# A change to a kernel

A Trainium2 kernel in Tile. Each change is traced through the code before it is run; then its result is given, and at the end why.

## The inputs

From the reference program:

~~~python
D_MODEL = 1024
BATCH = 1
SEQ = 1024
DEPTH = 2
GRID_W = 64
CTX_LEN = 256
EPS = 1e-6
POOL_GROUPS = 4
POOL_WINDOWS = (2, 4, 8, 16)
POOL_WIDTH = D_MODEL // 4
POOL_GROUP_DIM = POOL_WIDTH // POOL_GROUPS
HEAD_DIM = 128
N_Q_HEADS = (D_MODEL - POOL_WIDTH) // HEAD_DIM
N_KV_HEADS = 2
ATT_WIDTH = N_Q_HEADS * HEAD_DIM
KV_WIDTH = N_KV_HEADS * HEAD_DIM
Q_BLOCK = 128
ROPE_THETA = 10000.0
ROPE_FREQS = HEAD_DIM // 4
EVEN_SPLITS = (POOL_WIDTH, 2 * POOL_WIDTH, 2 * POOL_WIDTH + ATT_WIDTH,
               2 * POOL_WIDTH + ATT_WIDTH + KV_WIDTH, 2 * POOL_WIDTH + ATT_WIDTH + 2 * KV_WIDTH)
EVEN_IN = 2 * POOL_WIDTH + 2 * ATT_WIDTH + 2 * KV_WIDTH
EVEN_MIX = POOL_WIDTH + ATT_WIDTH
HY_ORDER = 2
HY_WIDTH = 3 * D_MODEL // 4
HY_EMB = 33
HY_BANDS = (HY_EMB - 1) // 2
HY_HIDDEN = 64
HY_DECAY_TARGET = 1e-2
HY_FAST_DECAY = 0.3
HY_SLOW_DECAY = 1.5
FN_WIDTH = D_MODEL - HY_WIDTH
ODD_IN = (HY_ORDER + 2) * HY_WIDTH + 2 * FN_WIDTH
ODD_MIX = HY_WIDTH + FN_WIDTH
def setup_inputs(seed=0):
    out = dict(first_inputs(seed))
    for name, value in second_inputs(seed + 1).items():
        if name != "x":
            out[name + "_2"] = value
    return out
def setup_inputs(seed=0):
    import zlib
    import numpy as np
    out = dict(_drawn_inputs(seed))
    spreads = {}
    factors = {'ctx': 8.0,
     'c_ctx': 5.512,
     'b_mod': 5.807,
     'norm_g': 2.7,
     'pool_scale': 5.599,
     'q_norm_g': 8.0,
     'k_norm_g': 8.0,
     'hy_conv_b': 8.0,
     'hy_b1': 7.104,
     'hy_b2': 5.239,
     'hy_freq': 8.0,
     'ssm_a_re_2': 200.0,
     'ssm_a_im_2': 28.344,
     'ssm_log_dt_2': 30.288,
     'ssm_b_re_2': 39.384,
     'ssm_b_im_2': 39.648,
     'ssm_c_re_2': 39.376,
     'ssm_c_im_2': 39.736}
    for name, (base, spread) in spreads.items():
        noise = np.random.default_rng([zlib.crc32(name.encode()), seed]).standard_normal(out[name].shape)
        drawn = base * np.exp(spread * noise) if base else spread * noise
        out[name] = jnp.asarray(drawn.astype(out[name].dtype))
    for name, factor in factors.items():
        out[name] = (out[name] * factor).astype(out[name].dtype)
    return out
~~~

## The kernel

This version passes the check below. Parts that the changes do not touch are left out, as marked.

~~~python
import math
from contextlib import ExitStack
import numpy as np
import concourse.bass as bass
import concourse.tile as tile
from concourse import mybir
from concourse.masks import make_identity
F32 = mybir.dt.float32
F32R = mybir.dt.float32r
AF = mybir.ActivationFunctionType
ALU = mybir.AluOpType
AX = mybir.AxisListType
PSUM = bass.MemoryType.PSUM
DRAM = bass.MemoryType.DRAM
P = 128
D = 1024
KT = D // P
L = 1024
HB = 512
CTX = 256
NT = 40
NS = 5
EPS = 1e-6
LN_EPS = 1e-5
ALPHA = 4 ** 0.25
FFN_KT = 22
FFN_CHUNKS = ((0, 6), (6, 12), (12, 17), (17, 22))
HALVES = (slice(0, HB), slice(HB, 2 * HB))
VECS = (("norm_g", 16), ("b_mod", 48), ("q_norm_g", 1), ("k_norm_g", 1), ("pool_scale", 2),
        ("hy_conv_w", 54), ("hy_conv_b", 18), ("final_g", 8), ("ssm_d_2", 8),
        ("ln_mix_g_2", 16), ("ln_mix_b_2", 16), ("ln_ffn_g_2", 16), ("ln_ffn_b_2", 16), ("cond", 16))
VOFF = {}
_o = 0
for _n, _w in VECS:
    VOFF[_n] = _o
    _o += _w
NVEC = _o
def weave(a, b, nb):
    done = 0.0
    for _ in a:
        done += nb
        while done >= 1.0:
            done -= 1.0
            if next(b, b) is b:
                break
    for _ in b:
        pass
class Core:
    def __init__(self, tc, ctx, d):
        self.tc, self.nc, self.d = tc, tc.nc, d
        nc = self.nc
        self.pool = ctx.enter_context(tc.tile_pool(name="sb", bufs=1))
        self.psum = ctx.enter_context(tc.tile_pool(name="ps", bufs=1, space=PSUM))
        self.dram = ctx.enter_context(tc.tile_pool(name="dr", bufs=1, space=DRAM))
        self.ident = self.c("ident", [P, P])
        make_identity(nc, self.ident)
        self.inv = self.c("inv", [P, 4])
        nc.gpsimd.memset(self.inv[:, 0:1], 1.0 / D)
        nc.gpsimd.memset(self.inv[:, 1:2], 1.0 / P)
        nc.gpsimd.memset(self.inv[:, 2:3], 1.0)
        nc.gpsimd.memset(self.inv[:, 3:4], 0.0)
        self.mhalf = self.c("mhalf", [P, 8])
        nc.gpsimd.memset(self.mhalf, -0.5)
        self.vec = self.c("vec", [P, NVEC])
        nc.sync.dma_start(self.vec, d["vecs"])
        self.bg = iter(())
    def tick(self, n=1):
        for _ in range(n):
            next(self.bg, None)
    def c(self, name, shape, dt=F32):
        return self.pool.tile(list(shape), dt, name=name, tag="c_" + name, bufs=1)
    def t(self, name, shape=(P, L), dt=F32):
        return self.pool.tile(list(shape), dt, name=name, tag="t", bufs=NT)
    def tr(self, name, shape=(P, L)):
        return self.t(name, shape, F32R)
    def s(self, name, shape, tag, bufs, dt=F32):
        return self.pool.tile(list(shape), dt, name=name, tag=tag, bufs=bufs)
    def scr(self, name, shape, dt=F32):
        return self.dram.tile(list(shape), dt, name=name, tag="d_" + name, bufs=1)
    def psB(self, name="pB", shape=(P, L)):
        return self.psum.tile(list(shape), F32, name=name, tag="B", bufs=2)
    def psb(self, name="pb", shape=(P, HB)):
        return self.psum.tile(list(shape), F32, name=name, tag="b", bufs=4)
    def v(self, name, i=0, n=1):
        o = VOFF[name] + i
        return self.vec[:, o:o + n]
    def weights(self, src, shape):
        nc = self.nc
        wt = self.s("wt", shape, "wt", 2)
        nc.sync.dma_start(wt, src)
        wh = self.s("wh", shape, "wh", 2, F32R)
        wl = self.s("wl", shape, "wl", 2, F32R)
        nc.scalar.copy(wh, wt)
        nc.vector.tensor_tensor(wl, wt, wh.bitcast(F32), op=ALU.subtract)
        return wh, wl
    def mm3(self, ps, lh, ll, rh, rl, first, last):
        mm = self.nc.tensor.matmul
        mm(ps, lh, rh, start=first, stop=False)
        mm(ps, lh, rl, start=False, stop=False)
        mm(ps, ll, rh, start=False, stop=last)
    def gemm(self, ps, w, acts, cols, order=None):
        wh, wl = w
        order = order or range(len(acts))
        for i, k in enumerate(order):
            h, l = acts[k]
            self.mm3(ps, wh[:, k], wl[:, k], h[:, cols], l[:, cols], i == 0, i == len(order) - 1)
    def split(self, src, h, l):
        self.nc.scalar.copy(h, src)
        self.nc.vector.tensor_tensor(l, src, h.bitcast(F32), op=ALU.subtract)
    def colsum(self, ps, acc, n, which, col0=0):
        for j in range(n):
            self.nc.tensor.matmul(ps[:, col0 + j:col0 + j + 1], acc[:, j * P:(j + 1) * P],
                                  self.inv[:, which:which + 1], start=True, stop=True)
    def rsqrt(self, var, n, eps):
        nc = self.nc
        v = self.s("rs_v", [P, 8], "rs_v", 4)
        r = self.s("rs_r", [P, 8], "rs_r", 4)
        nc.vector.tensor_scalar(v[:, :n], var, eps, None, op0=ALU.add)
        nc.gpsimd.tensor_tensor(r[:, :n], v[:, :n], self.mhalf[:, :n], op=ALU.pow)
        return r
    def bcast(self, ps, col, n):
        for j in range(n):
            self.nc.tensor.matmul(ps[:, j * P:(j + 1) * P], col[:, j:j + 1].to_broadcast([P, P]),
                                  self.ident, start=True, stop=True)
    def sq_acc(self, x, acc, first, n=HB):
        nc = self.nc
        if first:
            nc.scalar.activation(acc, x, AF.Square)
        else:
            q = self.s("sq", [P, HB], "s2", NS)
            nc.scalar.activation(q[:, :n], x, AF.Square)
            nc.vector.tensor_tensor(acc, acc, q[:, :n], op=ALU.add)
    def rms_half(self, xs, acc, hv, gain, shift, outs, n=HB):
        nc = self.nc
        m = n // P
        pc = self.psb("pc")
        self.colsum(pc, acc, m, 0)
        r = self.rsqrt(pc[:, :m], m, EPS)
        pr = self.psb("pr")
        self.bcast(pr, r, m)
        for k in range(KT):
            t = self.s("nt", [P, HB], "s2", NS)
            nc.vector.scalar_tensor_tensor(t[:, :n], xs[k][:, hv], gain[:, k:k + 1], pr[:, :n],
                                           op0=ALU.mult, op1=ALU.mult)
            h, l = outs[k]
            nc.scalar.activation(h[:, hv], t[:, :n], AF.Identity, bias=shift[:, k:k + 1])
            nc.vector.scalar_tensor_tensor(l[:, hv], t[:, :n], shift[:, k:k + 1], h[:, hv].bitcast(F32),
                                           op0=ALU.add, op1=ALU.subtract)
    def modulation0(self):
        nc, d = self.nc, self.d
        self.silu_c = self.c("silu_c", [P, 16])
        nc.scalar.activation(self.silu_c, self.v("cond", 0, 16), AF.Silu)
        mod = self.c("mod0", [P, 16, 2])
        pr = [self.psB("pmr") for _ in range(2)]
        for k in range(KT):
# ... lines 156 to 163 left out
        for c in range(2):
            nc.scalar.copy(rows[c][:2], pr[c][:2])
            for m in range(KT):
                o = 16 * c + 2 * m
                nc.tensor.matmul(pm[:, o:o + 2], rows[c][:2, m * P:(m + 1) * P], self.ident[:2, :2],
                                 start=True, stop=True)
        nc.vector.tensor_tensor(mod, pm[:, :32].rearrange("p (m c) -> p m c", c=2),
                                self.v("b_mod", 0, 16).unsqueeze(2).to_broadcast([P, 16, 2]), op=ALU.add)
        self.gain0 = self.c("gain0", [P, 2, KT])
        self.shift0 = self.c("shift0", [P, 2, KT])
        for c in range(2):
            nc.vector.scalar_tensor_tensor(self.gain0[:, c], mod[:, 8:16, c], 1.0, self.v("norm_g", 0, 8),
                                           op0=ALU.add, op1=ALU.mult)
            nc.vector.tensor_copy(self.shift0[:, c], mod[:, 0:8, c])
    def mod_cols(self, src, th, b0, out):
        nc = self.nc
        acc = self.t("macc")
        for k in range(KT):
            w = self.t("wm1")
            nc.sync.dma_start(w, src[k, th])
            c = self.silu_c[:, 2 * k:2 * k + 1]
            if k == 0:
                nc.vector.tensor_scalar(acc, w, c, None, op0=ALU.mult)
            else:
                nc.vector.scalar_tensor_tensor(acc, w, c, acc, op0=ALU.mult, op1=ALU.add)
            if k < KT - 1:
                yield
        pm = self.psb("pm1")
        self.colsum(pm, acc, 8, 2)
        nc.vector.tensor_tensor(out, pm[:, :8], self.v("b_mod", b0, 8), op=ALU.add)
        yield
    def load_consts(self):
        nc, d = self.nc, self.d
        self.rotT = self.c("rotT", [P, P])
        nc.sync.dma_start(self.rotT, d["rot_t"])
        self.poolc = self.c("poolc", [P, 34])
        nc.sync.dma_start(self.poolc, d["pool_c"])
        self.poolw = self.c("poolw", [P, 2, P])
        nc.sync.dma_start(self.poolw, d["pool_w"])
        self.hyw = self.c("hyw", [P, 3, 18])
        self.hyb = self.c("hyb", [P, 18])
        nc.vector.tensor_copy(self.hyw, self.v("hy_conv_w", 0, 54).rearrange("p (a b) -> p a b", a=3))
        nc.vector.tensor_copy(self.hyb, self.v("hy_conv_b", 0, 18))
    def panel(self, src, acts, name="pB", w=None):
        w = w or self.weights(src, [P, KT, P])
        pB = self.psB(name)
        for hv in HALVES:
            self.gemm(pB[:, hv], w, acts, hv)
        return pB
    def ev_norm(self):
        nc, d = self.nc, self.d
        self.tick(1)
        self.modulation0()
        xs = []
# ... lines 218 to 229 left out
        for k in range(KT):
            self.sq_acc(xc[k // 4][:, k % 4], cacc, k == 0, CTX)
        self.tick(5)
        hs = [(self.tr("hh"), self.tr("hl")) for _ in range(KT)]
        for hv in HALVES:
# ... lines 235 to 241 left out
    def pool_mix(self, i, pv, sg):
        nc = self.nc
        W = L + 16
# ... lines 245 to 250 left out
        add = lambda o, x, y: nc.vector.tensor_tensor(o, x, y, op=ALU.add)
# ... lines 252 to 276 left out
    def rope(self, qg, out):
        nc = self.nc
        rt = self.t("rt")
        for hv in HALVES:
            pr = self.psb("prot")
            nc.tensor.matmul(pr, self.rotT, qg[:, hv], start=True, stop=True)
            nc.vector.tensor_tensor(rt[:, hv], pr, self.rp_s[:, hv], op=ALU.mult)
        nc.vector.tensor_tensor(out, qg, self.rp_c, op=ALU.mult)
        nc.vector.tensor_tensor(out, out, rt, op=ALU.add)
    def head_scale(self, src, n, which):
        nc = self.nc
        sq = self.t("hsq")
        nc.scalar.activation(sq[:, :n], src, AF.Square)
        pc = self.psb("pcq")
        self.colsum(pc, sq, n // P, which)
        return self.rsqrt(pc[:, :n // P], n // P, EPS)
    def ev_in(self, hs, hc):
# ... lines 294 to 306 left out
        for h in range(6):
            pg = pg2[h] if h < 2 else self.panel(wsrc[14 + h], hs, "pbg")
            sg = self.t("bg")
            nc.scalar.activation(sg, pg, AF.Silu)
            nc.gpsimd.dma_start(self.bg_d[h], sg)
            self.tick(6)
        scls = []
        for h in range(6):
# ... lines 315 to 325 left out
            nc.gpsimd.dma_start(self.q_d[h, 1], ql.bitcast(F32))
            self.tick(8)
        ks = []
        kc = self.tr("kc", (P, 2, 2, CTX))
        for kv in range(2):
# ... lines 331 to 352 left out
            ks.append((kh, kl, kc[:, kv, 0], kc[:, kv, 1]))
            self.tick(8)
        vH = [self.tr("vH", (P, 4, CTX)) for _ in range(2)]
        vL = [self.tr("vL", (P, 4, CTX)) for _ in range(2)]
        vC = self.tr("vC", (P, 2, 2, CTX))
        ws = [self.weights(d["w_ev_v"][i], [P, 4, CTX]) for i in range(2)]
        for j in (4, 0, 1, 2, 3):
# ... lines 360 to 372 left out
            else:
                self.split(pv, vC[:, 0], vC[:, 1])
            self.tick(3)
        for i in range(2):
            pa = self.panel(wsrc[i], hs, "pav")
# ... lines 378 to 382 left out
    def ev_attn(self, ks, vs, scls):
# ... lines 384 to 387 left out
        def head(h):
            qh, ql = self.tr("qh"), self.tr("ql")
            nc.sync.dma_start(qh.bitcast(F32), self.q_d[h, 0])
            nc.sync.dma_start(ql.bitcast(F32), self.q_d[h, 1])
            bg = self.t("bgl")
            nc.sync.dma_start(bg, self.bg_d[h])
            heads[h] = qh, ql, scls[h], bg
        def scores(h, pr, es):
            qh, ql, scl, _ = heads[h]
# ... lines 397 to 407 left out
                st = self.s("st", [P, 8], "st", 6)
                sq = scl[:, qt:qt + 1]
                nc.vector.tensor_reduce(st[:, 1:2], pc[:, cc], axis=AX.X, op=ALU.max)
                nc.vector.tensor_reduce(st[:, 0:1], ps, axis=AX.X, op=ALU.max)
                nc.vector.tensor_scalar(st[:, 3:4], st[:, 0:1], st[:, 1:2], -1.0, op0=ALU.max, op1=ALU.mult)
                nc.vector.tensor_tensor(st[:, 3:4], st[:, 3:4], sq, op=ALU.mult)
                em = self.t("em")
                ec = self.s("ec", [P, CTX], "s1", 5)
                nc.scalar.activation(em, ps, AF.Exp, bias=st[:, 3:4], scale=sq, accum_out=st[:, 4:5])
                nc.scalar.activation(ec, pc[:, cc], AF.Exp, bias=st[:, 3:4], scale=sq, accum_out=st[:, 5:6])
                nc.vector.tensor_tensor(st[:, 6:7], st[:, 4:5], st[:, 5:6], op=ALU.add)
                nc.vector.reciprocal(st[:, 7:8], st[:, 6:7])
                nc.scalar.activation(em, em, AF.Copy, scale=st[:, 7:8])
                nc.vector.tensor_scalar(ec, ec, st[:, 7:8], None, op0=ALU.mult)
                es.append((ec, em))
                yield
        def output(h, pr, es):
            dc = slice((h // 3) * P, (h // 3 + 1) * P)
            pts = {}
            def weights_t(g):
                pt = self.psb("pt")
                for j in range(2):
                    kt = 2 * g + j
                    for i in range(2):
                        ec, em = es[i]
                        src = ec[:, kt * P:(kt + 1) * P] if kt < 2 else em[:, (kt - 2) * P:(kt - 1) * P]
                        o = (2 * j + i) * P
                        nc.tensor.transpose(pt[:, o:o + P], src, self.ident)
                pT = self.tr("pT", (P, 2, HB))
                self.split(pt, pT[:, 0], pT[:, 1])
                pts[g] = pT
            def product(g):
                pT = pts.pop(g)
                for j in range(2):
                    kt = 2 * g + j
                    if kt < 2:
                        vh, vl = vC[:, 0, kt, dc], vC[:, 1, kt, dc]
                    else:
                        tt = kt - 2
                        vh, vl = vH[tt // 4][:, tt % 4, dc], vL[tt // 4][:, tt % 4, dc]
                    c2 = slice(j * CTX, (j + 1) * CTX)
                    self.mm3(po[:, :CTX], vh, vl, pT[:, 0, c2], pT[:, 1, c2], kt == 0, kt == 9)
            weights_t(0)
            weights_t(1)
            yield
            po = self.psb("po")
            product(0)
            weights_t(2)
            yield
            product(1)
            yield
            weights_t(3)
            product(2)
            weights_t(4)
            product(3)
            yield
            product(4)
            cs = slice(pr * CTX, (pr + 1) * CTX)
            bg = heads[h][3]
            if h < 3:
                nc.vector.tensor_tensor(y[2 + h][:, cs], po[:, :CTX], bg[:, cs], op=ALU.mult)
                if pr == 3:
                    nc.gpsimd.dma_start(self.y_d[2 + h], y[2 + h])
            else:
                yo = self.s("yo", [P, CTX], "s1", 5)
                nc.vector.tensor_tensor(yo, po[:, :CTX], bg[:, cs], op=ALU.mult)
                self.split(yo, y[2 + h][0][:, cs], y[2 + h][1][:, cs])
        units = [(h, pr) for h in range(6) for pr in range(4)]
        head(0)
        es = []
        for _ in scores(*units[0], es):
            pass
        for n, (h, pr) in enumerate(units):
            if pr == 0:
                y[2 + h] = self.t("yf") if h < 3 else (self.tr("yh"), self.tr("yl"))
            if pr == 2 and h < 5:
                head(h + 1)
            nxt = []
            sc = scores(*units[n + 1], nxt) if n + 1 < len(units) else iter(())
            o = output(h, pr, es)
            next(o)
            next(sc, None)
            next(o)
            next(sc, None)
            next(o)
            next(sc, None)
            next(o)
            next(sc, None)
            next(o, None)
            es = nxt
            next(self.mod1, None)
            if n % 2:
                next(self.mod1, None)
            self.tick(1)
        for i in range(5):
            t = self.t("yr")
            nc.sync.dma_start(t, self.y_d[i])
            y[i] = self.tr("yh"), self.tr("yl")
            self.split(t, *y[i])
        return y
    def out_proj(self, wsrc, acts, evac, order=None, ticks=0):
        for hv in HALVES:
            for m in range(KT):
                w = self.weights(wsrc[m], [P, KT, P])
                pb = self.psb("pout")
                self.gemm(pb, w, acts, hv, order)
                evac(m, hv, pb)
                self.tick(ticks)
    def ev_out(self, y, x1_d):
        nc, d = self.nc, self.d
        xs = [self.t("x1") for _ in range(KT)]
        acc = self.t("acc1")
        def evac(m, hv, pb):
            xr = self.s("xr", [P, HB], "s2", NS)
            nc.gpsimd.dma_start(xr, d["x_t"][m][:, hv])
            nc.vector.scalar_tensor_tensor(xs[m][:, hv], pb, self.gate0[:, m:m + 1], xr, op0=ALU.mult, op1=ALU.add)
            nc.gpsimd.dma_start(x1_d[m][:, hv], xs[m][:, hv])
            self.sq_acc(xs[m][:, hv], acc[:, hv], m == 0)
        self.out_proj(d["w_evo"], y, evac, (5, 6, 7, 0, 1, 2, 3, 4), 1)
        return xs, acc
    def hy_filters(self):
        nc, d = self.nc, self.d
        emb = self.t("emb")
        nc.sync.dma_start(emb[:33], d["hy_emb"])
        w1 = self.s("hw1", [33, 64], "s1", 5)
        nc.sync.dma_start(w1, d["hy_w1"][0])
        w2 = self.s("hw2", [P, 64], "s1", 5)
        hv3 = self.c("hv3", [P, 3])
        for r in (slice(0, 64), slice(64, P)):
            nc.sync.dma_start(w2[r], d["hy_w2"][0])
            nc.sync.dma_start(hv3[r], d["hy_v"])
        yield
        ts, stt = nc.vector.tensor_scalar, nc.vector.scalar_tensor_tensor
        magic = 12582912.0
        c1, c2 = 6.28125, 0.0019350051879882812
        c3 = 2 * math.pi - c1 - c2
        pi = 3.1415925
        src = None
        for li in range(2):
            a, y = self.s("ha", [P, HB], "s2", NS), self.s("hn", [P, HB], "s2", NS)
            pb = self.psb("ph")
            for i, hv in enumerate(HALVES):
                r = slice(64 * i, 64 * i + 64)
                if li == 0:
                    nc.tensor.matmul(pb[r], w1, emb[:33, hv], start=True, stop=True)
                else:
                    nc.tensor.matmul(pb[r], w2[r], src[r], start=True, stop=True)
            ts(a, pb, hv3[:, li:li + 1], hv3[:, 2:3], op0=ALU.add, op1=ALU.mult)
            ts(y, a, 1.0 / (2 * math.pi), magic, op0=ALU.mult, op1=ALU.add)
            ts(y, y, magic, None, op0=ALU.subtract)
            for c in (c1, c2, c3):
                stt(a, y, -c, a, op0=ALU.mult, op1=ALU.add)
            ts(a, a, pi, -pi, op0=ALU.min, op1=ALU.max)
            src = self.s("hd", [P, HB], "s2", NS)
            nc.scalar.activation(src, a, AF.Sin)
            yield
        hl = self.tr("hsl", (P, 2, HB))
        self.split(src, hl[:, 0], hl[:, 1])
        hs = self.tr("hs", (P, 2, HB))
        for i in range(2):
            for part in range(2):
                nc.gpsimd.dma_start(hs[64 * part:64 * part + 64, i].bitcast(F32),
                                    hl[64 * i:64 * i + 64, part].bitcast(F32))
        self.hs2 = hs.rearrange("p a b -> p (a b)")
        yield
    def evac(self, pb):
        t = self.s("ev", [P, HB], "s2", NS)
        self.nc.scalar.copy(t, pb)
        return t
    def cpair(self, out, a, b, sg):
        tt = self.nc.vector.tensor_tensor
        o = out.rearrange("p x c n -> p (x c) n")
        ends, mid = o[:, 0::3], o[:, 2:0:-1]
        bs = b[:, ::-1]
        tt(ends if sg > 0 else mid, a, bs, op=ALU.subtract)
        tt(mid if sg > 0 else ends, a, bs, op=ALU.add)
    def dft8(self, x, sg, sl):
        nc = self.nc
        tt, stt = nc.vector.tensor_tensor, nc.vector.scalar_tensor_tensor
        sh = (P, 4, 2, P)
        r = math.sqrt(0.5)
        S, Dd = self.t("fS", sh), self.t("fD", sh)
        for j in range(2):
            a, b = x(j)
# ... lines 592 to 594 left out
        TU = self.t("fT", sh)
        tt(TU[:, 0:2], S[:, 0:2], S[:, 2:4], op=ALU.add)
        tt(TU[:, 2:4], S[:, 0:2], S[:, 2:4], op=ALU.subtract)
        X = self.t("fX", sh)
# ... lines 599 to 602 left out
        Q = self.s("fQ", [P, 2, 2, P], "s2", NS)
        tt(Q[:, 0], Dd[:, 1], Dd[:, 3], op=ALU.subtract)
        tt(Q[:, 1], Dd[:, 1], Dd[:, 3], op=ALU.add)
        A = self.t("fA", sh)
        self.cpair(A[:, 0:2], Dd[:, 0], Dd[:, 2], sg)
        self.cpair(A[:, 2:4], Q[:, 0], Q[:, 1], sg)
        X = self.t("fX", sh)
        stt(X[:, 0:2], A[:, 2:4], r, A[:, 0:2], op0=ALU.mult, op1=ALU.add)
        stt(X[:, 2:4], A[:, 2:4], -r, A[:, 0:2], op0=ALU.mult, op1=ALU.add)
        yield 1, X
    T2 = ((0, 4, 2, 6), (1, 7, 5, 3))
    POS = {t: 4 * i + j for i, o in enumerate(T2) for j, t in enumerate(o)}
    def dft_tables(self, names):
        for n in names:
            self.dft[n] = self.t(n, (P, 8, P))
            self.nc.sync.dma_start(self.dft[n], self.d["dft_" + n])
    def hy_prep(self):
        nc, d = self.nc, self.d
        self.khat = self.scr("khat", [3, 2, 2, 2, P, 4, 2, P])
        yield from self.hy_filters()
        self.dft = {}
        self.dft_tables(("fcos", "fnsin", "fsin"))
        for g in range(3):
            w = self.t("w3")
            nc.sync.dma_start(w[:64], d["hy_w3"][:, g])
            w3 = self.tr("w3h"), self.tr("w3l")
            self.split(w[:64], w3[0][:64], w3[1][:64])
            nc.gpsimd.dma_start(w3[0][64:].bitcast(F32), w3[0][:64].bitcast(F32))
            dec = [self.t("dec", (P, 4, CTX)) for _ in range(2)]
            for i in range(2):
                nc.sync.dma_start(dec[i], d["hy_decay"][g][:, 4 * i:4 * i + 4])
            yield
            for o in range(2):
                skip = self.s("skip", [1, CTX], "s1", 5)
                nc.sync.dma_start(skip, d["hy_skip"][:, o, g * CTX:(g + 1) * CTX])
                for ct in range(2):
                    yield from self.hy_spectrum(g, o, ct, w3, dec, skip[:, ct * P:(ct + 1) * P])
    def hy_spectrum(self, g, o, ct, w3, dec, skip):
        nc = self.nc
        v = nc.vector
        tt = v.tensor_tensor
        mm = nc.tensor.matmul
        hsr = self.hs2.rearrange("p (a b) -> p b a", b=8)
        cs = slice((2 * o + ct) * CTX, (2 * o + ct + 1) * CTX)
        hk = [self.t("hk", (P, 4, 2, P)) for _ in range(2)]
        h = lambda n: hk[n // 4][:, n % 4]
        acc = self.s("hacc", [P, HB], "s2", NS)
        for n in range(0, 8, 2):
            pb = self.psb("pf")
            for i in range(2):
                ob = pb[:, i * CTX:(i + 1) * CTX]
                mm(ob, hsr[:, n + i], w3[0][:, cs], start=True, stop=False)
                mm(ob, hsr[:64, n + i], w3[1][:64, cs], start=False, stop=True)
            hv = hk[n // 4][:, n % 4:n % 4 + 2]
            dc = dec[n // 4][:, n % 4:n % 4 + 2, ct * P:(ct + 1) * P].unsqueeze(2).to_broadcast([P, 2, 2, P])
            tt(hv, pb.rearrange("p (n d c) -> p n d c", n=2, d=2), dc, op=ALU.mult)
            ab = acc if n == 0 else self.s("hab", [P, HB], "s2", NS)
            nc.scalar.activation(ab, hv.rearrange("p n d c -> p (n d c)"), AF.Abs)
            if n:
                tt(acc, acc, ab, op=ALU.add)
            yield
        l1 = self.psb("pl1")
        for j in range(4):
            mm(l1[:, 0:1], acc[:, j * P:(j + 1) * P], self.inv[:, 2:3], start=j == 0, stop=j == 3)
        rn = self.s("rn", [P, 2], "st", 6)
        v.tensor_scalar(rn[:, 1:2], l1[:, 0:1], EPS, None, op0=ALU.add)
        v.reciprocal(rn[:, 0:1], rn[:, 1:2])
        col = 6 + 6 * o + 2 * g + ct
        v.tensor_scalar(self.hyw[:, :, col], self.hyw[:, :, col], rn[:, 0:1], None, op0=ALU.mult)
        tt(self.hyb[:, col:col + 1], self.hyb[:, col:col + 1], rn[:, 0:1], op=ALU.mult)
        pr = self.psb("pl1r")
        mm(pr[:1, :P], rn[:, 1:2], self.ident, start=True, stop=True)
        row = self.s("hrow", [1, P], "s1", 5)
        tt(row, pr[:1, :P], skip, op=ALU.mult)
        tt(hk[0][:1, 0, 0], hk[0][:1, 0, 0], row, op=ALU.add)
        v.memset(hk[0][:1, 0, 1], 0.0)
        yield
        fc, fn, fs = self.dft["fcos"], self.dft["fnsin"], self.dft["fsin"]
        def x(j):
            out = []
            for base in (2 * j, 2 * j + 4):
                pb = self.psb("pk")
                p4 = pb.rearrange("p (n c k) -> p n c k", n=2, c=2)
                for i in range(2):
                    m = base + i
                    w = (8 - m) % 8
                    for c, (t0, t1) in enumerate(((fc, fc), (fn, fs))):
                        mm(p4[:, i, c], t0[:, m], h(m)[:, 0], start=True, stop=False)
                        mm(p4[:, i, c], t1[:, w], h(w)[:, 1], start=False, stop=True)
                out.append(p4)
            ev = self.evac(out[1].rearrange("p n c k -> p (n c k)"))
            return out[0], ev.rearrange("p (n c k) -> p n c k", n=2, c=2)
        for r in self.dft8(x, -1, (slice(0, 2), slice(2, 4))):
            if r is not None:
                nc.gpsimd.dma_start(self.khat[g, ct, o, r[0]], r[1])
            yield
    def od_norm(self, xs, acc):
        hs = [(self.tr("hh"), self.tr("hl")) for _ in range(KT)]
        for hv in HALVES:
            self.rms_half(xs, acc[:, hv], hv, self.gain1, self.shift1, hs)
        return hs
    def modulation1(self):
        d = self.d
        self.gate0 = self.c("gate0", [P, KT])
        yield from self.mod_cols(d["w_mod0"], 2, 16, self.gate0)
        mod = self.c("mod1", [P, 24])
        for th in range(3):
            yield from self.mod_cols(d["w_mod1"], th, 24 + 8 * th, mod[:, 8 * th:8 * th + 8])
        self.gain1 = self.c("gain1", [P, KT])
        self.nc.vector.scalar_tensor_tensor(self.gain1, mod[:, 8:16], 1.0, self.v("norm_g", 8, 8),
                                            op0=ALU.add, op1=ALU.mult)
        self.shift1, self.gate1 = mod[:, 0:8], mod[:, 16:24]
    def conv3(self, ti, pu):
        nc = self.nc
        c0 = self.t("cv")
        nc.scalar.activation(c0, pu, AF.Identity, bias=self.hyb[:, ti:ti + 1], scale=self.hyw[:, 1, ti:ti + 1])
        stt = nc.vector.scalar_tensor_tensor
        stt(c0[:, 1:], pu[:, :L - 1], self.hyw[:, 0, ti:ti + 1], c0[:, 1:], op0=ALU.mult, op1=ALU.add)
        stt(c0[:, :L - 1], pu[:, 1:], self.hyw[:, 2, ti:ti + 1], c0[:, :L - 1], op0=ALU.mult, op1=ALU.add)
        return c0
    def hy_panels(self, c, hs):
        nc = self.nc
        w = self.d["w_od"]
        nat = self.nat[c] = []
        for part in range(3):
            ti = 6 * part + c
            c0 = self.conv3(ti, self.panel(w[ti], hs, "pu"))
            cr = c0.rearrange("p (a b) -> p b a", b=8)
            n = self.t("nat", (P, 8, P))
            for i, order in enumerate(self.T2):
                pb = self.psb("ptn")
                for j, t2 in enumerate(order):
                    nc.tensor.transpose(pb[:, j * P:(j + 1) * P], cr[:, t2], self.ident)
                nc.scalar.copy(n[:, 4 * i:4 * i + 4], pb.rearrange("p (a b) -> p a b", a=4))
            nat.append(n)
            yield
        pg = self.panel(w[18 + c], hs, "phg")
        sg = self.t("hsg")
        nc.scalar.activation(sg, pg, AF.Silu)
        nat.append(sg)
        yield
    def hy_conv(self, c, y):
        nc = self.nc
        g, ct = divmod(c, 2)
        v = nc.vector
        tt = v.tensor_tensor
        mm = nc.tensor.matmul
        fc, fn, ic, isn = (self.dft[n] for n in ("fcos", "fnsin", "icos", "insin"))
        nat = self.nat.pop(c)
        for o in range(2):
            z = nat[o]
            kh = [self.t("kh", (P, 4, 2, P)) for _ in range(2)]
            for i in range(2):
                nc.sync.dma_start(kh[i], self.khat[g, ct, o, i])
            def x(j):
                out = []
                for base in (2 * j, 2 * j + 4):
                    pb = self.psb("pz")
                    p4 = pb.rearrange("p (n c k) -> p n c k", n=2, c=2)
                    for i in range(2):
                        m = base + i
                        mm(p4[:, i, 0], fc[:, m], z[:, self.POS[m]], start=True, stop=True)
                        mm(p4[:, i, 1], fn[:, m], z[:, self.POS[m]], start=True, stop=True)
                    out.append(p4)
                ev = self.evac(out[1].rearrange("p n c k -> p (n c k)"))
                return out[0], ev.rearrange("p (n c k) -> p n c k", n=2, c=2)
            Y = []
            for r in self.dft8(x, -1, (slice(0, 2), slice(2, 4))):
                if r is not None:
                    i, X = r
                    kb = lambda q: kh[i][:, :, q:q + 1].to_broadcast([P, 4, 2, P])
                    m2 = self.t("m2", (P, 4, 2, P))
                    tt(m2, X, kb(1), op=ALU.mult)
                    tt(X, X, kb(0), op=ALU.mult)
                    tt(X[:, :, 0], X[:, :, 0], m2[:, :, 1], op=ALU.subtract)
                    tt(X[:, :, 1], X[:, :, 1], m2[:, :, 0], op=ALU.add)
                    Y.append(X)
                yield
            def xi(j):
                q = Y[j]
                return (q[:, 0::3], q[:, 2:0:-1]) if j else (q[:, 0::2], q[:, 1::2])
            for r in self.dft8(xi, 1, (slice(0, 4, 2), slice(1, 4, 2))):
                if r is not None:
                    i, B = r
                    pb = self.psb("py")
                    for j, t2 in enumerate(self.T2[i]):
                        cs = slice(j * P, (j + 1) * P)
                        mm(pb[:, cs], ic[:, t2], B[:, j, 0], start=True, stop=False)
                        mm(pb[:, cs], isn[:, t2], B[:, j, 1], start=False, stop=True)
                    dst = nat[o + 1][:, 4 * i:4 * i + 4]
                    tt(dst, dst, pb.rearrange("p (a b) -> p a b", a=4), op=ALU.mult)
                yield
        z, sg = nat[2], nat[3]
        sr = sg.rearrange("p (a b) -> p b a", b=8)
        for i in range(2):
            pb = self.psb("ptb")
            for j in range(4):
                nc.tensor.transpose(pb[:, j * P:(j + 1) * P], z[:, self.POS[2 * j + i]], self.ident)
            tt(sr[:, i::2], sr[:, i::2], pb.rearrange("p (a b) -> p a b", a=4), op=ALU.mult)
        if c < 4:
            nc.gpsimd.dma_start(self.y_d[c], sg)
        else:
# ... lines 805 to 870 left out
    def od_mix(self, hs):
# ... lines 872 to 877 left out
        for _ in self.hy_panels(0, hs):
            self.tick(3)
        for c in range(6):
            if c < 5:
# ... lines 882 to 890 left out
    def od_out(self, y, x1_d):
        nc, d = self.nc, self.d
        xs = [self.t("x2") for _ in range(KT)]
        acc = self.t("acc2")
        def evac(m, hv, pb):
            xr = self.s("xr", [P, HB], "s2", NS)
            nc.gpsimd.dma_start(xr, x1_d[m][:, hv])
            nc.vector.scalar_tensor_tensor(xs[m][:, hv], pb, self.gate1[:, m:m + 1], xr, op0=ALU.mult, op1=ALU.add)
            self.sq_acc(xs[m][:, hv], acc[:, hv], m == 0)
        self.out_proj(d["w_odo"], y, evac, (0, 1, 2, 3, 4, 6, 7, 5), 1)
        return xs, acc
    def cmul(self, o_re, o_im, a_re, a_im, b_re, b_im, tmp, conj=False):
        tt = self.nc.vector.tensor_tensor
        tt(o_re, a_re, b_re, op=ALU.mult)
        tt(tmp, a_im, b_im, op=ALU.mult)
        tt(o_re, o_re, tmp, op=ALU.add if conj else ALU.subtract)
        tt(o_im, a_im, b_re, op=ALU.mult)
        tt(tmp, a_re, b_im, op=ALU.mult)
        tt(o_im, o_im, tmp, op=ALU.subtract if conj else ALU.add)
    def s5_prep(self):
        nc, d = self.nc, self.d
        v = nc.vector
        ts, tt, stt = v.tensor_scalar, v.tensor_tensor, v.scalar_tensor_tensor
        ws = self.t("s5ws", (P, 32, 32))
        slot = iter(range(32))
        new = lambda: ws[:, next(slot)]
        prm = self.t("s5prm", (P, 3, 32))
        nc.sync.dma_start(prm, d["s5_a"])
# ... lines 919 to 922 left out
        def horner(r, cs, out):
            ts(out, r, cs[0], None, op0=ALU.mult)
            for c in cs[1:]:
                stt(out, out, c, r, op0=ALU.add, op1=ALU.mult)
        k0, r0, p0 = new(), new(), new()
        ki = self.s("s5ki", [P, 32], "st32", 1, mybir.dt.int32)
        def exp(x, out):
            ts(r0, x, -87.0, 88.0, op0=ALU.max, op1=ALU.min)
            ts(k0, r0, math.log2(math.e), magic, op0=ALU.mult, op1=ALU.add)
            ts(k0, k0, magic, None, op0=ALU.subtract)
            stt(r0, k0, -0.693359375, r0, op0=ALU.mult, op1=ALU.add)
            stt(r0, k0, 2.12194440e-4, r0, op0=ALU.mult, op1=ALU.add)
            horner(r0, [1.0 / math.factorial(n) for n in range(7, 0, -1)], p0)
            ts(p0, p0, 1.0, None, op0=ALU.add)
            ts(ki, k0, 127.0, 8388608.0, op0=ALU.add, op1=ALU.mult)
            tt(out, p0, ki.bitcast(F32), op=ALU.mult)
# ... lines 939 to 1008 left out
        def sqr(o_re, o_im, x_re, x_im):
            tt(tmp, x_re, x_re, op=ALU.mult)
            tt(a, x_im, x_im, op=ALU.mult)
            tt(b, x_re, x_im, op=ALU.mult)
            tt(o_re, tmp, a, op=ALU.subtract)
            ts(o_im, b, 2.0, None, op0=ALU.mult)
# ... lines 1015 to 1026 left out
        for q in range(8):
            yield from self.s5_batch_prep(q)
    def s5_batch_prep(self, q):
        nc, d = self.nc, self.d
# ... lines 1031 to 1034 left out
        T = [self.t("s5T", (P, 4, 8, 16)) for _ in range(2)]
# ... lines 1036 to 1043 left out
        E = self.t("s5E", (P, 8, 2, 64))
# ... lines 1045 to 1052 left out
        for j in range(4):
            o = pg[:, j * 32:(j + 1) * 32]
            nc.tensor.matmul(o, T[0][:, j].rearrange("p t h -> p (t h)"), cbk[:, 0, j], start=True, stop=False)
            nc.tensor.matmul(o, T[1][:, j].rearrange("p t h -> p (t h)"), cbk[:, 2, j], start=False, stop=True)
        G = self.s("s5G", [P, P], "s1", 5)
        nc.scalar.copy(G, pg[:, :P])
# ... lines 1059 to 1107 left out
    def s5_main(self):
# ... lines 1109 to 1112 left out
        def load(b):
            ts = {}
            for n, sh, src in (("U", (P, 8, P), self.xg_d[b].rearrange("t h g c -> (t h) g c")),
                               ("E", (P, 8, 2, 64), self.e_d[b]), ("ph", (P, 2, 4, P), self.p_d[b]),
                               ("D", (P, 8, P), self.m_d[b]), ("Co", (P, 2, 4, P), self.c_d[b])):
                ts[n] = self.t("s5" + n, sh)
                nc.sync.dma_start(ts[n], src)
            st[b] = ts
        def states(b):
# ... lines 1122 to 1136 left out
            S = self.t("s5S", (P, 2, 4, P))
# ... lines 1138 to 1142 left out
        def outputs(b):
            ts = st[b]
            U, Dm, Co, S = ts["U"], ts["D"], ts["Co"], ts["S"]
            Y = self.t("s5Y", (P, 8, P))
            for hb in range(2):
                py = self.psb("py5")
                for j in range(4):
                    g = 2 * j + hb
                    o = py[:, j * P:(j + 1) * P]
                    r = slice(hb * 64, hb * 64 + 64)
                    nc.tensor.matmul(o, Dm[:, g], U[:, g], start=True, stop=False)
                    nc.tensor.matmul(o, Co[r, 0, j], S[r, 0, j], start=False, stop=False)
                    nc.tensor.matmul(o, Co[r, 1, j], S[r, 1, j], start=False, stop=True)
                nc.scalar.copy(Y[:, hb::2], py.rearrange("p (g c) -> p g c", g=4))
            nc.sync.dma_start(y_d[b].rearrange("t h g c -> (t h) g c"), Y)
# ... lines 1158 to 1187 left out
    def s5_glu(self, hs):
# ... lines 1189 to 1199 left out
        return zs
    def mix_out(self, wsrc, acts, res_d, perm=False):
        nc = self.nc
        xs = [self.t("r") for _ in range(KT)]
# ... lines 1204 to 1219 left out
    def stats(self, m, hv, xs, s1, s2):
        tt = self.nc.vector.tensor_tensor
        self.sq_acc(xs[m][:, hv], s2[:, hv], m == 0)
        if m == 1:
            tt(s1[:, hv], xs[0][:, hv], xs[1][:, hv], op=ALU.add)
        elif m > 1:
            tt(s1[:, hv], s1[:, hv], xs[m][:, hv], op=ALU.add)
# ... lines 1227 to 1245 left out
    def ln_split(self, st, g, b, keep, res_d=None):
# ... lines 1247 to 1252 left out
        for hv in HALVES:
            def emit(k, t, bk):
                h, l = hs[k]
                nc.scalar.activation(h[:, hv], t, AF.Identity, bias=bk)
                nc.vector.scalar_tensor_tensor(l[:, hv], t, bk, h[:, hv].bitcast(F32),
                                               op0=ALU.add, op1=ALU.subtract)
                if keep:
                    nc.scalar.activation(acc[k][:, hv], t, AF.Identity, bias=ab[:, k:k + 1], scale=ALPHA)
                if res_d is not None:
                    o = self.s("lo", [P, HB], "s2", NS)
                    nc.scalar.activation(o, t, AF.Identity, bias=bk)
                    nc.gpsimd.dma_start(res_d[k * P:(k + 1) * P, hv], o)
# ... lines 1265 to 1311 left out
    def sb_q(self, i, hs):
        nc = self.nc
        pq = self.panel(self.d["w_sbq"][i], hs, "psq")
        qh, ql = self.tr("sqh"), self.tr("sql")
        nc.scalar.activation(qh, pq, AF.Copy, scale=0.125)
        nc.vector.scalar_tensor_tensor(ql, pq, 0.125, qh.bitcast(F32), op0=ALU.mult, op1=ALU.subtract)
        q2 = [self.tr("q2") for _ in range(2)]
        for e in range(2):
            own = slice(64 * e, 64 * e + 64)
            for r in (slice(0, 64), slice(64, 128)):
                nc.sync.dma_start(q2[e][r].bitcast(F32), qh[own].bitcast(F32))
        return q2, ql
    def sb_k(self, i, hs):
        nc = self.nc
        pk = self.panel(self.d["w_sbq"][8 + i], hs, "psk")
        kh, kl = self.tr("skh"), self.tr("skl")
        self.split(pk, kh, kl)
        k2 = [self.tr("k2") for _ in range(2)]
        for e in range(2):
            own, oth = slice(64 * e, 64 * e + 64), slice(64 - 64 * e, 128 - 64 * e)
            nc.sync.dma_start(k2[e][own].bitcast(F32), kh[own].bitcast(F32))
            nc.sync.dma_start(k2[e][oth].bitcast(F32), kl[own].bitcast(F32))
        return k2
    def sb_weights(self, qk, e, j):
# ... lines 1336 to 1338 left out
        W = []
        for qt in (2 * j, 2 * j + 1):
# ... lines 1341 to 1344 left out
            for c0, c1 in ch:
                ks = slice(qt * P + c0, qt * P + c1)
                nc.tensor.matmul(ps[:, c0:c1], q2[e][:, qc], k2[e][:, ks], start=True, stop=False)
                if c0 == 0:
                    nc.tensor.matmul(ps[:, :P], self.identr, self.sbmask, start=False, stop=False)
            for c0, c1 in ch:
                ks = slice(qt * P + c0, qt * P + c1)
                nc.tensor.matmul(ps[:, c0:c1], ql[own, qc], k2[e][own, ks], start=False, stop=True)
            if n <= HB:
                t = self.t("sbb", (P, 2, HB))
# ... lines 1355 to 1364 left out
    def sb_out(self, i, e, j, W, vt, yo):
# ... lines 1366 to 1373 left out
        for b0 in range(0, len(blocks), 4):
# ... lines 1375 to 1382 left out
            s = 0
            while s < len(bl):
                kt = bl[s][0]
                last = kt == q0
                cs = slice(s * P, (s + (1 if last else 2)) * P)
                vv = vt[kt // 2][:, kt % 2, hd].rearrange("p a b -> p (a b)")
                o = po[:, :P] if last else po[:, :CTX]
                nc.tensor.matmul(o, vv, wT[:, 0, cs], start=first, stop=False)
                nc.tensor.matmul(o, vv, wT[:, 1, cs], start=False, stop=last)
                first = False
                s += 1 if last else 2
        qs = slice(q0 * P, q0 * P + CTX)
# ... lines 1395 to 1397 left out
    def sb_mix(self, hs):
# ... lines 1399 to 1409 left out
        W = self.sb_weights(qk[0], 0, 0)
        yo = None
        for n, (i, e, j) in enumerate(units):
# ... lines 1413 to 1427 left out
            W = Wn
# ... lines 1429 to 1439 left out
    def final_ln(self, st, g, b, out):
        nc = self.nc
        for hv in HALVES:
            def emit(k, t, bk):
                o = self.s("fo", [P, HB], "s2", NS)
                nc.scalar.activation(o, t, AF.Identity, bias=bk)
                nc.sync.dma_start(out[k * P:(k + 1) * P, hv], o)
            self.ln_half(st, hv, g, b, emit)
    def block2(self, out):
# ... lines 1449 to 1455 left out
        h2_d = self.scr("h2_d", [D, L])
        hs, _ = self.ln_split(st, v("ln_ffn_g_2", 0), v("ln_ffn_b_2", 0), False, h2_d)
        ys = self.sb_mix(hs)
        st = self.mix_out(d["w_sbo"], ys, h2_d)
# ... lines 1460 to 1462 left out
def panels(w):
    k, n = w.shape
    return np.ascontiguousarray(w.reshape(k // P, P, n // P, P).transpose(2, 1, 0, 3))
def cols(a):
    return np.asarray(a).reshape(-1, P).T
def host(inp):
# ... lines 1469 to 1478 left out
    cond = np.stack([cols(f["c"][0]), cols(f["c_ctx"])], axis=2).reshape(P, 16)
    src = dict(norm_g=cols(f["norm_g"]), b_mod=cols(f["b_mod"]), q_norm_g=cols(f["q_norm_g"]),
               k_norm_g=cols(f["k_norm_g"]), pool_scale=cols(f["pool_scale"]),
               hy_conv_w=cols(f["hy_conv_w"]), hy_conv_b=cols(f["hy_conv_b"]), final_g=cols(f["final_g"]),
               ssm_d_2=cols(f["ssm_d_2"]), ln_mix_g_2=cols(f["ln_mix_g_2"]), ln_mix_b_2=cols(f["ln_mix_b_2"]),
               ln_ffn_g_2=cols(f["ln_ffn_g_2"]), ln_ffn_b_2=cols(f["ln_ffn_b_2"]), cond=cond)
    a["vecs"] = np.concatenate([src[n] for n, _ in VECS], axis=1)
    rot = np.zeros((P, P), np.float32)
    for ax in range(2):
        for i in range(32):
            rot[ax * 64 + i, ax * 64 + 32 + i] = -1.0
            rot[ax * 64 + 32 + i, ax * 64 + i] = 1.0
    a["rot_t"] = rot.T
    t = np.arange(L)
    inv = np.float32(10000.0) ** (-np.arange(32, dtype=np.float32) / np.float32(32))
    rp = np.zeros((2, P, L), np.float32)
    for ax, idx in ((0, t // 64), (1, t % 64)):
        ang = (idx.astype(np.float32)[None, :] * inv[:, None]).astype(np.float64)
        for hf in range(2):
            sl = slice(ax * 64 + hf * 32, ax * 64 + hf * 32 + 32)
            rp[0, sl], rp[1, sl] = np.cos(ang), np.sin(ang)
    a["rope"] = rp
    pc = np.zeros((P, 34), np.float32)
    for g, w in enumerate((2, 4, 8, 16)):
        i, r = g // 2, slice((g % 2) * 64, (g % 2) * 64 + 64)
        pc[r, i] = 1.0 / w
        cnt = np.clip(t + w // 2, 0, L) - np.clip(t - w // 2, 0, L)
        pc[r, 2 + 16 * i:10 + 16 * i] = 1.0 / cnt[:8]
        pc[r, 10 + 16 * i:18 + 16 * i] = 1.0 / cnt[-8:]
    a["pool_c"] = pc
    pw = np.zeros((P, 2, P), np.float32)
    for g in range(4):
        i, r = g // 2, slice((g % 2) * 64, (g % 2) * 64 + 64)
        pw[r, i, r] = f["pool_w"][0, g]
    a["pool_w"] = pw
    a["w_od"] = panels(f["od_w_in"][0])
    a["w_odo"] = panels(f["od_w_out"][0])
    f32 = np.float32
    lin = np.linspace(0.0, 1.0, L, dtype=f32)
    wv = f32(2.0 * math.pi) * np.arange(L, dtype=f32) / f32(L)
    fv = np.linspace(1e-4, 15, 16, dtype=f32)
    ang = (fv[:, None] * wv[None, :]).astype(np.float64)
    a["hy_emb"] = np.concatenate([lin[None], np.cos(ang), -np.sin(ang)], axis=0)
    a["hy_w1"], a["hy_w2"], a["hy_skip"] = f["hy_w1"], f["hy_w2"], f["hy_skip"]
    a["hy_v"] = np.stack([f["hy_b1"][0], f["hy_b2"][0], f["hy_freq"][0]], axis=1)
    a["hy_w3"] = f["hy_w3"][0].reshape(64, 2, 2, 3, 2, 128).transpose(0, 3, 1, 4, 2, 5).reshape(64, 3, 1024)
    dl = np.linspace(math.log(1e-2) / 1.5, math.log(1e-2) / 0.3, 768, dtype=f32)
    dec = np.exp((-lin[:, None] * np.abs(dl)[None, :]).astype(np.float64))
    a["hy_decay"] = dec.reshape(P, 8, 3, 256).transpose(2, 0, 1, 3)
    n1, n2, k1 = np.arange(P)[:, None, None], np.arange(8)[None, :, None], np.arange(P)[None, None, :]
    ph = 2 * math.pi * (((8 * n1 + n2) * (4 * k1 + 1)) % 4096) / 4096
    a["dft_fcos"], a["dft_fsin"], a["dft_fnsin"] = np.cos(ph), np.sin(ph), -np.sin(ph)
    a["dft_icos"] = np.cos(ph).transpose(2, 1, 0) / 1024
    a["dft_insin"] = -np.sin(ph).transpose(2, 1, 0) / 1024
    a["fn_w"] = f["fn_w"][0].reshape(2, P, 256).transpose(1, 0, 2)
    pd = 2 * math.pi * ((np.arange(256)[:, None] * np.arange(256)[None, :]) % 256) / 256
    a["fn_cd"] = np.concatenate([np.cos(pd), np.sin(pd)], axis=1).reshape(2, P, 512).transpose(1, 0, 2)
    pt = 2 * math.pi * ((np.arange(L)[:, None] * np.arange(HB)[None, :]) % L) / L
    a["fn_cs"] = np.stack([np.cos(pt), np.sin(pt)], axis=1).reshape(8, P, 2, HB) / 512
    a["alt_c"] = (1.0 - 2.0 * (np.arange(P) % 2))[:, None] / 512
    pair = lambda x: x.reshape(32, P, *x.shape[2:]).swapaxes(0, 1)
    g2 = lambda n: f[n + "_2"][0]
    a["s5_a"] = np.stack([pair(g2("ssm_a_re")), pair(g2("ssm_a_im")),
                          pair(np.repeat(g2("ssm_log_dt")[:, None], 64, axis=1))], axis=1)
    a["s5_b"] = np.stack([pair(g2("ssm_b_re")), pair(g2("ssm_b_im"))], axis=1)
    cs = [g2(n).transpose(0, 2, 1) for n in ("ssm_c_re", "ssm_c_im")]
    a["s5_c"] = np.stack([pair(c) for c in cs], axis=1)
    cb = np.zeros((2, 32, 2, 64, 2, 16), np.float32)
    for c in range(2):
        for e in range(2):
            cb[c, :, e, :, e, :] = cs[c].reshape(32, 2, 64, 16)[:, e]
    a["s5_cb"] = cb.reshape(2, 32, P, 32).transpose(2, 0, 1, 3)
    a["w_glu"] = panels(g2("ssm_w_glu"))
    a["w_s5o"] = panels(g2("ssm_w_out"))
    for i in range(2):
        a[f"w_gu{i}"] = panels(f["ffn_w_gu_2"][i])
        a[f"w_dn{i}"] = panels(f["ffn_w_down_2"][i])
    qkv = g2("sb_w_qkv")
    a["w_sbq"] = panels(qkv[:, :2 * D])
    a["w_sbv"] = qkv[:, 2 * D:].reshape(2, 4, P, 4, 256).transpose(3, 0, 2, 1, 4)
    a["w_sbo"] = panels(g2("sb_w_o"))
    r = np.arange(P)
    a["sb_mask"] = np.where(r[None, :] <= r[:, None], -1e30, 0.0)
    return {k: np.ascontiguousarray(v, dtype=np.float32) for k, v in a.items()}
def build(tc, d, out):
    with ExitStack() as ctx:
        K = Core(tc, ctx, d)
        K.load_consts()
        K.bg = K.hy_prep()
        hs, hc = K.ev_norm()
        ks, vs, scls = K.ev_in(hs, hc)
        for _ in K.bg:
            pass
        K.bg = K.s5_prep()
        K.mod1 = K.modulation1()
        y = K.ev_attn(ks, vs, scls)
        for _ in K.mod1:
            pass
        x1_d = K.scr("x1_d", [KT, P, L])
        xs, acc = K.ev_out(y, x1_d)
        hs = K.od_norm(xs, acc)
        y = K.od_mix(hs)
        xs, acc = K.od_out(y, x1_d)
        K.final_norm(xs, acc)
        for _ in K.bg:
            pass
        K.block2(out)
def kernel(**inputs):
    import concourse.bacc as _bacc
    from concourse.bass_utils import run_bass_kernel_spmd as _run
    arrays = host(inputs)
    nc = _bacc.Bacc("TRN2", target_bir_lowering=False, num_devices=1)
    d = {n: nc.dram_tensor(n, a.shape, F32, kind="ExternalInput").ap() for n, a in arrays.items()}
    out = nc.dram_tensor("out", (D, L), F32, kind="ExternalOutput").ap()
    with tile.TileContext(nc, auto_bufs=True) as tc:
        build(tc, d, out)
    r = _run(nc, [arrays], core_ids=[0])
    return np.ascontiguousarray(r.results[0]["out"][:, ::-1].T)[None]
~~~

## The check

Each version is built for the chip and then run in the instruction-level simulator with its race detector on. The run must end, and the outputs must be finite and agree with the reference within bounds. A version can fail by a data race, a semaphore race, a deadlock, NaN or inf, wrong values, a read of memory that it has not written, or a refusal by the build. The simulator fills memory that was never written with NaN and refuses most reads of bytes that still belong to an earlier tile. Tile gives a tile its slot at its first write; tiles of one tag take their slots in the order in which the code first writes them, while other ready work may be reordered; a deadlock over slots is found when the kernel is built.

## Change 1, to the kernel above

~~~diff
--- before.py
+++ after.py
@@ -1,5 +1,6 @@
 import math
 from contextlib import ExitStack
+from itertools import chain
 import numpy as np
 import concourse.bass as bass
 import concourse.tile as tile
@@ -495,10 +496,8 @@
             next(sc, None)
             next(o, None)
             es = nxt
-            next(self.mod1, None)
-            if n % 2:
-                next(self.mod1, None)
-            self.tick(1)
+            if n % 3 == 0:
+                self.tick(1)
         for i in range(5):
             t = self.t("yr")
             nc.sync.dma_start(t, self.y_d[i])
@@ -697,21 +696,26 @@
                 nc.gpsimd.dma_start(self.khat[g, ct, o, r[0]], r[1])
             yield
     def od_norm(self, xs, acc):
+        while not self.ready1:
+            self.tick()
         hs = [(self.tr("hh"), self.tr("hl")) for _ in range(KT)]
         for hv in HALVES:
             self.rms_half(xs, acc[:, hv], hv, self.gain1, self.shift1, hs)
         return hs
     def modulation1(self):
         d = self.d
+        self.ready1 = False
         self.gate0 = self.c("gate0", [P, KT])
         yield from self.mod_cols(d["w_mod0"], 2, 16, self.gate0)
         mod = self.c("mod1", [P, 24])
+        self.gain1 = self.c("gain1", [P, KT])
+        self.shift1, self.gate1 = mod[:, 0:8], mod[:, 16:24]
         for th in range(3):
             yield from self.mod_cols(d["w_mod1"], th, 24 + 8 * th, mod[:, 8 * th:8 * th + 8])
-        self.gain1 = self.c("gain1", [P, KT])
-        self.nc.vector.scalar_tensor_tensor(self.gain1, mod[:, 8:16], 1.0, self.v("norm_g", 8, 8),
-                                            op0=ALU.add, op1=ALU.mult)
-        self.shift1, self.gate1 = mod[:, 0:8], mod[:, 16:24]
+            if th == 1:
+                self.nc.vector.scalar_tensor_tensor(self.gain1, mod[:, 8:16], 1.0, self.v("norm_g", 8, 8),
+                                                    op0=ALU.add, op1=ALU.mult)
+                self.ready1 = True
     def conv3(self, ti, pu):
         nc = self.nc
         c0 = self.t("cv")
@@ -1569,11 +1573,8 @@
         ks, vs, scls = K.ev_in(hs, hc)
         for _ in K.bg:
             pass
-        K.bg = K.s5_prep()
-        K.mod1 = K.modulation1()
+        K.bg = chain(K.modulation1(), K.s5_prep())
         y = K.ev_attn(ks, vs, scls)
-        for _ in K.mod1:
-            pass
         x1_d = K.scr("x1_d", [KT, P, L])
         xs, acc = K.ev_out(y, x1_d)
         hs = K.od_norm(xs, acc)
~~~

### Trace

1. The hunks, in order.
   - Import: `chain` from itertools.
   - `ev_attn`: the three `self.mod1` lines and the per-unit tick become `if n % 3 == 0: self.tick(1)`. This touches tag "t" (`macc`, `wm1`), tag "b" (`pm1`) and constant tile `gate0`.
   - `od_norm`: a loop ticks until `self.ready1`.
   - `modulation1`: sets `ready1`, binds `gain1`, `shift1` and `gate1` early, and writes `gain1` after the `th == 1` pass.
   - `build`: `K.bg` is `chain(K.modulation1(), K.s5_prep())`. The full drain of `mod1` before `ev_out` is removed.

2. Steps of one `mod_cols`. The loop runs k = 0..7 and `if k < KT - 1: yield` gives seven yields, k = 0..6. The eighth `next` runs k = 7, then `self.colsum(pm, acc, 8, 2)`, then the `tensor_tensor` that writes `out`, then the final `yield`. So `out` is written in exactly the eighth advance. The four calls together take 32 advances.

3. Is `gate0` written before `ev_out` reads it? The units are 6 × 4 = 24, n = 0..23. `n % 3 == 0` holds at 0, 3, 6, 9, 12, 15, 18, 21, which is eight ticks. The first tick enters `modulation1`, sets `ready1 = False`, binds `gate0` and runs k = 0. A middle one, n = 9, runs k = 3. The last, n = 21, runs k = 7 and writes `gate0`. Reads come later, in `evac`: `self.gate0[:, m:m + 1]`. There is no slack, but the count is exact. Parts of `ev_attn` are left out; an extra tick there would only advance the chain further.

4. Is the order between that write and those reads kept on the machine? `gate0` is written by VectorE and read by VectorE in `scalar_tensor_tensor` as a per-partition scalar. The Trainium skill warns that such a same-engine read can be stale without a semaphore. The write is an ordinary traced access to a pool tile that comes first in code order, so Tile records the dependency and emits the wait. The removed Python drain carried no wait of its own; it could only fix code order.

5. `ev_out` ticks. `out_proj(..., 1)` ticks once for each of 2 × 8 panels, giving advances 9 to 24. Advance 9 resumes after `gate0`, makes `mod` and `gain1`, binds `self.shift1, self.gate1`, and starts th = 0. Advance 16 writes `mod[:, 0:8]`; 17 to 24 run th = 1, and 24 writes `mod[:, 8:16]` and yields. The `if th == 1` body has not run yet, because it follows that yield.

6. `od_norm`. `ready1` exists since advance 1 and is still False. Tick 25 leaves th = 1's generator, writes `gain1` from `mod[:, 8:16]` and `self.v("norm_g", 8, 8)`, sets `ready1 = True`, then enters th = 2 and runs its k = 0 before yielding. The loop ends after one turn. It could spin for ever only if the chain were exhausted with the flag False, which these counts exclude. `rms_half` then reads `gain1` and `shift1`, both written.

7. Is `gate1`, that is `mod[:, 16:24]`, written before `od_out`? Advance 32 writes it, seven ticks after `od_norm`. `od_mix` prints `for _ in self.hy_panels(0, hs): self.tick(3)`. `hy_panels` yields three times in its part loop and once at the end, so twelve ticks follow. Advance 32 falls in the third group. `od_out`'s `self.gate1[:, m:m + 1]` comes well after.

8. Disjoint columns of `mod`: `shift1` reads 0:8 while th = 2 later writes 16:24, and `gain1` reads 8:16. No value is overwritten, whatever the granularity of the tracking.

9. Slots of "t" in `ev_out`. Live: `y` 16, `x1` 8, `acc1` 1, `macc` 1, `wm1` about 1, so 27 of 40. The s5 workspace, formerly allocated by then, is absent. In `od_norm`: `x1` 8, `acc1` 1, `macc` and `wm1` 2, `hh`/`hl` 16, also 27. In `ev_attn` only `macc` remains where `macc` and the s5 tiles `s5ws`, `s5prm` could both be held before. Pressure there falls.

10. Slots in `od_mix`. The first ticks hold one `macc` across yields; from tick 33 on, `s5_prep` starts, holding `s5ws` and `s5prm`. A hand count of what is printed gives `hs` 16, four DFT tables, two `nat` groups 8, `cv` 1, `kh` 2 and about five `dft8` and product tiles: 36. With the two s5 tiles that is 38, under 40 but near it. Which s5 temporaries span a yield stands in left-out lines of `s5_prep` and `s5_batch_prep`. No overflow can be shown from the printed lines.

11. PSUM tag "b", four slots. `pm1` is allocated, filled by eight matmuls with N = 1 and read by one `tensor_tensor`, all inside one advance. In `out_proj` the tick follows `evac(m, hv, pb)`, so `pout` has had its last read. In `od_norm` the tick precedes `pc` and `pr`. No `pm1` outlives an advance, so no cycle arises there. Each colsum matmul is `start=True, stop=True` on its own column, so a cleared bank bit loses no partial sum.

12. Does anything need s5 results early? `build` still has `for _ in K.bg: pass` after `final_norm` and before `block2`. The chain is one iterator, so that drain finishes `s5_prep` entirely. `s5_main` is the printed reader of `self.e_d`, `p_d`, `m_d` and `c_d`.

13. Names. No other printed line uses `self.mod1`. `chain` is not rebound in printed code; `ch` in `sb_weights` is another name. The moved operands are SBUF tiles on VectorE as before; `pm[:, :8]` is the only PSUM input of its instruction.

14. Weighing. The riskiest new access is `evac`'s read of `gate0`, closed by the eight ticks at n = 0..21 against the eight advances of `mod_cols`. `gain1` is closed by the `ready1` loop and `gate1` by the twelve ticks of `hy_panels(0)`. The remaining doubt is a slot deadlock in `od_mix`, where s5 work now begins later; nothing printed leads to it. The forecast is a pass.

Verdict before the run: it passes the check (chance of passing: 80 in 100).

### Result

The version passed the check.

## Why change 1 passed

A near version read memory that it had not written, or went out of bounds:

~~~text
RuntimeError: Attempt to read data for sbuf tensor gain1_6746 (id: 867) accessed memory that's potentially conflicting with
  - poolw_81 (line 72, 
~~~

From that version to this one:

~~~diff
--- before.py
+++ after.py
@@ -697,4 +697,6 @@
             yield
     def od_norm(self, xs, acc):
+        while not self.ready1:
+            self.tick()
         hs = [(self.tr("hh"), self.tr("hl")) for _ in range(KT)]
         for hv in HALVES:
@@ -703,4 +705,5 @@
     def modulation1(self):
         d = self.d
+        self.ready1 = False
         self.gate0 = self.c("gate0", [P, KT])
         yield from self.mod_cols(d["w_mod0"], 2, 16, self.gate0)
@@ -713,4 +716,5 @@
                 self.nc.vector.scalar_tensor_tensor(self.gain1, mod[:, 8:16], 1.0, self.v("norm_g", 8, 8),
                                                     op0=ALU.add, op1=ALU.mult)
+                self.ready1 = True
     def conv3(self, ti, pu):
         nc = self.nc
~~~

The easiest place to break is `rms_half` reading `gain[:, k:k + 1]` from `gain1`. Each `mod_cols` takes eight advances, and the last writes `out` and then yields. The eight units with `n % 3 == 0` in `ev_attn` finish `gate0`. The sixteen ticks of `out_proj` finish th = 0 and th = 1, reaching advance 24.

The write of `gain1` stands after that last yield, so it runs only in advance 25, and no tick of `ev_out` supplies it. `while not self.ready1:` with `self.tick()` supplies exactly one, before `hs` is made and `rms_half` reads.

The near version has the same early `self.gain1 = self.c("gain1", [P, KT])` but no such loop. `od_norm` therefore read a bound tile with no earlier write in code order, and the message names it: `gain1_6746`, with bytes possibly conflicting with `poolw_81`. The deciding rule comes from the code and the stated check: Tile orders only accesses already written in the code, and a tile gets its slot at its first write.

In the kernel before the change, the 36 advances of `mod1` in `ev_attn` had already written `gain1` when `for _ in K.mod1: pass` ran ahead of `ev_out`. `gate1` is written in advance 32, within the twelve ticks of `hy_panels(0, hs)`, and the later drain of `K.bg` finishes s5 before `block2`.

On a chip. No chip run of this version is shown, and a pass in the simulator leaves that open.

The trace in hindsight. The forecast was right. Step 6 decided it: tick 25 writes `gain1` from `mod[:, 8:16]` and ends the loop. Steps 2, 3, 5 and 7 recount correctly: 8 advances per `mod_cols`, ticks at n = 0 to 21, advances 9 to 24, `gate1` at 32.

Step 10's 38 rests on a partial count, with the s5 temporaries and `y` of `od_mix` unprinted. The pass settles its slot deadlock doubt for the build.

To carry over. When a generator's drain is replaced by counted ticks, find the advance in which each result is written. A statement placed after the last `yield` of an inner generator needs one advance more than that generator's own count.
